# A change to a kernel

A Trainium2 kernel in Tile. Each change is traced through the code before it is run; then its result is given, and at the end why.

## The inputs

From the reference program:

~~~python
D_MODEL = 1024
BATCH = 1
SEQ = 256
DEPTH = 1
CHUNK = 64
CONV_K = 4
GDN_HEADS = D_MODEL // 128
GDN_DK = 128
GDN_DV = 128
GDN_QK = GDN_HEADS * GDN_DK
GDN_V = GDN_HEADS * GDN_DV
GDN_CONV_CH = 2 * GDN_QK + GDN_V
SSD_P = 64
SSD_HEADS = D_MODEL // SSD_P
SSD_G = 2
SSD_N = 128
SSD_INNER = SSD_HEADS * SSD_P
SSD_BC = SSD_G * SSD_N
SSD_CONV_CH = SSD_INNER + 2 * SSD_BC
MIX_WIDTH = GDN_V + SSD_INNER
IN_WIDTH = GDN_CONV_CH + GDN_V + 2 * GDN_HEADS + SSD_INNER + SSD_CONV_CH + SSD_HEADS
N_EXPERTS = 32
TOP_K = 4
D_FF = D_MODEL
SWIGLU_ALPHA = 1.702
SWIGLU_LIMIT = 7.0
EXPERT_BLOCK = 128
EPS = 1e-6
kernel_name = "hybrid_gdn_ssd_moe_adaln_block"
_first_inputs = setup_inputs
_narrow_inputs = setup_inputs
~~~

The reference program's inputs, by name, type and shape:

~~~text
x: float32 [1, 256, 1024]
c: float32 [1, 1024]
ada_w: float32 [1, 1024, 6144]
ada_b: float32 [1, 6144]
norm1_g: float32 [1, 1024]
norm2_g: float32 [1, 1024]
w_in: float32 [1, 1024, 6688]
gdn_conv_w: float32 [1, 4, 3072]
gdn_a_log: float32 [1, 8]
gdn_dt_bias: float32 [1, 8]
gdn_norm_g: float32 [1, 128]
ssd_conv_w: float32 [1, 4, 1536]
ssd_conv_b: float32 [1, 1536]
ssd_a_log: float32 [1, 16]
ssd_dt_bias: float32 [1, 16]
ssd_d: float32 [1, 16]
ssd_norm_g: float32 [1, 1024]
w_out: float32 [1, 2048, 1024]
router_w: float32 [1, 1024, 32]
router_b: float32 [1, 32]
moe_w_gu: float32 [1, 32, 1024, 2048]
moe_b_gu: float32 [1, 32, 2048]
moe_w_down: float32 [1, 32, 1024, 1024]
moe_b_down: float32 [1, 32, 1024]
final_g: float32 [1024]
~~~

## The kernel

This version passes the check below. Parts that the changes do not touch are left out, as marked.

~~~python
from contextlib import ExitStack, nullcontext
import concourse.bass as bass
import concourse.tile as tile
from concourse import mybir
from concourse._compat import with_exitstack
import concourse._compat as _compat
def _warn_once_fixed(msg, *args, **kwargs):
    pass
_compat.warn_once_per_call_stack = _warn_once_fixed
_compat.log.warn_once_per_call_stack = _warn_once_fixed
try:
    import concourse.bass as _b
    _b.log.warn_once_per_call_stack = _warn_once_fixed
except Exception:
    pass
FT = mybir.dt.float32
I32 = mybir.dt.int32
BF = mybir.dt.bfloat16
FR = mybir.dt.float32r
AF = mybir.ActivationFunctionType
OP = mybir.AluOpType
PSUM = bass.MemoryType.PSUM
AX = mybir.AxisListType
D = 1024
KT = D // 128
SEQ = 256
NH = 8
NS = 16
NE = 32
EPS = 1e-6
CAP = 64
XCAP = 32
XMAX = (SEQ - CAP) // XCAP
RING = 5
SLOTS = ("g", "odd", "c", "w", "s1", "yh", "yl", "even", "xd", "s2", "s3", "w", "w", "w", "w", "hh", "hl", "wh", "wl",
         "xT")
@with_exitstack
def trunk_kernel(ctx: ExitStack, tc: tile.TileContext, x, c, ada_w, ada_b, norm1_g, norm2_g, w_in,
# ... lines 39 to 42 left out
    V, S, T, G = nc.vector, nc.scalar, nc.tensor, nc.gpsimd
    dbg = dbg or {}
    def dump(name, ap):
        if name in dbg:
            nc.gpsimd.dma_start(dbg[name], ap)
    const = ctx.enter_context(tc.tile_pool(name="const", bufs=1))
    ring = ctx.enter_context(tc.tile_pool(name="ring", bufs=1, reuse_waits="tile"))
    front = ExitStack()
    gd = front.enter_context(tc.tile_pool(name="gdn", bufs=1))
    fr = front.enter_context(tc.tile_pool(name="front", bufs=1))
    fc = front.enter_context(tc.tile_pool(name="frontc", bufs=1))
    ps = front.enter_context(tc.tile_pool(name="psum", bufs=1, space=PSUM))
    ps2 = front.enter_context(tc.tile_pool(name="psum2", bufs=1, space=PSUM))
    def slot(tag, name, dt=FT, size=2048):
        return ring.tile([128, size], dt, name=name, tag=tag, bufs=RING if tag == "w" else 1)
    def load(src, shape, tag="w", after=None, chain=False):
        w = slot(tag, "w")
        n = 1
        for s in shape:
            n *= s
        v = w[:, :n]
        if len(shape) == 2:
            v = v.rearrange("p (a b) -> p a b", a=shape[0])
        with tc.issue_after(after.ins) if after else nullcontext():
            ins = nc.sync.dma_start(v, src)
        return (v, ins) if chain else v
    def pmm():
        return ps2.tile([128, 512], FT, name="mm", tag="mm", bufs=2)
    def pg():
        return ps.tile([128, 512], FT, name="g", tag="g", bufs=4)
    def piv():
        return ps2.tile([128, 2, 512], FT, name="iv", tag="iv", bufs=1)
    def ts(t):
        return slice(t * 128, t * 128 + 128)
    crows = fc.tile([8, 128], FT)
    nc.sync.dma_start(crows, c.rearrange("o (a p) -> (o a) p", p=128))
    ROW = {}
    def load_rows(tile_, col0, queue, what):
        r = 0
        for name, ap, n in what:
            queue.dma_start(tile_[r:r + n], ap.rearrange("o (a p) -> (o a) p", p=128))
            ROW[name] = col0 + r
            r += n
    rows = fc.tile([56, 128], FT)
    load_rows(rows, 0, nc.sync, (("n1", norm1_g, 8), ("ab", ada_b, 48)))
    xt = const.tile([128, 2, D], FT)
# ... lines 89 to 94 left out
    def part(tag, off, shape):
        if tag not in parts:
            parts[tag] = slot(tag, "t_" + tag)
        n = 1
        for d in shape:
            n *= d
        v = parts[tag][:, off:off + n]
        names = "abcd"[:len(shape)]
        return v if len(shape) == 1 else v.rearrange("p (" + " ".join(names) + ") -> p " + " ".join(names),
                                                     **{k: d for k, d in zip(names[1:], shape[1:])})
    BC = part("s3", 0, [4, SEQ])
    whs, wls = slot("wh", "whs", FR), slot("wl", "wls", FR)
    nth = {}
    def turn(name, n=2):
        nth[name] = (nth.get(name, -1) + 1) % n
        return nth[name]
    taken = [0]
    def tmp(n, dt=FT):
        taken[0] += n
        v = scratch[:, taken[0] - n:taken[0]]
        return v if dt is FT else v.bitcast(dt)
    ji = tmp(128, I32)
    G.iota(ji, pattern=[[1, 128]], base=0, channel_multiplier=-1)
# ... lines 118 to 121 left out
    rows2 = const.tile([48, 128], FT)
    load_rows(rows2, 64, nc.gpsimd, (("n2", norm2_g, 8), ("scb", ssd_conv_b, 12), ("sng", ssd_norm_g, 8),
                                     ("gng", gdn_norm_g, 1), ("fg", final_g.rearrange("(o d) -> o d", o=1), 8)))
    wbd = fc.tile([128, KT, 32], FT)
    nc.gpsimd.dma_start(wbd[:, :, 0:16], w_in[:, :, 4096:4112].rearrange("o (k p) n -> p (o k) n", p=128))
    nc.gpsimd.dma_start(wbd[:, :, 16:32], w_in[:, :, 6672:6688].rearrange("o (k p) n -> p (o k) n", p=128))
    prow = fc.tile([1, 96], FT)
    r0 = 0
    PR = {}
# ... lines 131 to 139 left out
    rw = fc.tile([128, KT, NE], FT)
    nc.gpsimd.dma_start(rw, router_w.rearrange("o (k p) e -> p (o k) e", p=128))
    g1b = fc.tile([128, D], FT)
    g2p = {cap: const.tile([128, D * cap // 128], FT, name=f"g2p{cap}") for cap in (CAP, XCAP)}
    ident = const.tile([128, 128], FT)
    V.tensor_scalar(ident, ji, 0.0, None, op0=OP.is_equal)
    incl = fc.tile([128, 128], FT)
    V.tensor_scalar(incl, ji, 0.0, None, op0=OP.is_ge)
    after_r = fc.tile([128, 128], FR, name="after")
    V.tensor_scalar(after_r, ji, 0.0, None, op0=OP.is_lt)
    after = after_r.bitcast(FT)
    before = fc.tile([128, 128], FT)
    V.tensor_scalar(before, ji, 0.0, None, op0=OP.is_gt)
    ones_r = fc.tile([128, 128], FR, name="ones")
    V.tensor_scalar(ones_r, ji, 0.0, 1.0, op0=OP.mult, op1=OP.add)
    ones = ones_r.bitcast(FT)
    half_r = fc.tile([128, 2, 128], FR, name="half")
# ... lines 157 to 161 left out
    colc = fc.tile([128, 4], FT)
# ... lines 163 to 166 left out
    quarter = fc.tile([128, 128], FT)
# ... lines 168 to 174 left out
    l64f = const.tile([128, 64], FT)
# ... lines 176 to 180 left out
    incl64 = fc.tile([128, 64], FT)
    V.tensor_tensor(incl64, l64f, s64f, op=OP.is_ge)
    id64 = fc.tile([128, 64], FT)
# ... lines 184 to 186 left out
    after_br = fc.tile([128, 128], FR, name="afterb")
# ... lines 188 to 193 left out
    for b in (1, 2, 4, 8, 16, 32):
        V.tensor_scalar(lvl, x64f, float(b), None, op0=OP.is_ge)
        m = fc.tile([128, 64], FT, name=f"mls{b}")
        V.scalar_tensor_tensor(m, x64f, float(2 * b), lvl, op0=OP.is_lt, op1=OP.mult)
        mls[b] = m
        if b == 1:
            m1sl = fc.tile([128, 64], FT)
            V.tensor_tensor(m1sl, m, incl64, op=OP.mult)
        V.tensor_tensor(m, m, lt64, op=OP.mult)
    def rsqrt(v, shape, pool, name):
        y = pool.tile(shape, FT, name=name + "y")
        t = pool.tile(shape, FT, name=name + "t")
        yi = y.bitcast(I32)
        V.tensor_scalar(yi, v.bitcast(I32), 1, None, op0=OP.logical_shift_right)
        V.tensor_scalar(yi, yi, -1.0, float(0x5F3759DF), op0=OP.mult, op1=OP.add)
        for it in range(3):
            V.tensor_tensor(t, y, y, op=OP.mult)
            V.scalar_tensor_tensor(t, t, -0.5, v, op0=OP.mult, op1=OP.mult)
            V.scalar_tensor_tensor(y, t, 1.5, y, op0=OP.add, op1=OP.mult)
        return y
    cact = fc.tile([128, KT], FT)
    cth = fc.tile([128, KT], FT)
# ... lines 216 to 220 left out
    cols = fc.tile([128, 128], FT)
    def to_cols(r, n, c0):
        p = pg()
        T.transpose(p[:, :n], r[:n], ident[:n, :n])
        V.tensor_copy(cols[:, c0:c0 + n], p[:, :n])
    to_cols(rows, 56, 0)
    def col(name, n):
        return cols[:, ROW[name]:ROW[name] + n]
    def row_bcast(p, r, n, start):
        src, r = (rows2[:37], r - 64) if r >= 64 else (rows[:56], r)
        m = src.shape[0]
        for i in range(n):
            T.matmul(p[:, ts(i)], ident[:m, r + i:r + i + 1].to_broadcast([m, 128]), src,
                     start=start, stop=start or i == n - 1)
    A1 = fc.tile([128, KT], FT)
    sh1 = fc.tile([128, KT], FT)
    A2 = const.tile([128, KT], FT)
    sh2 = const.tile([128, KT], FT)
    def run_all(gen):
        for _ in gen:
            pass
    units, issued, done, oacc = [], [0], [0], []
    class Job:
        def __init__(self, unit, i):
            self.unit, self.i = unit, i
# ... lines 246 to 259 left out
        def mm(self, part):
            self.unit.mm(self, part)
        def post(self):
            self.unit.post(self)
    class Win:
        def __init__(self, c0, *use):
            self.c0, self.use = c0, use
            self.jobs = [Job(self, i) for i in range(2)]
        def load(self):
            self.w = load(win_src[:, :, self.c0:self.c0 + 256], [KT, 256])
        def half(self, i):
            return self.w[:, :, ts(i)]
        def shaped(self, v):
            return v.rearrange("p (k m) -> p k m", k=KT)
        def mm(self, job, part):
            wh, wl = self.shaped(job.wh), self.shaped(job.wl)
            if part == 0:
                job.p = pmm()[:, :SEQ]
            for k in range(part * KT // 2, (part + 1) * KT // 2):
                for j, (a, b) in enumerate(((wh, 0), (wh, 1), (wl, 0))):
                    T.matmul(job.p, a[:, k], hs[b][:, k], start=(k == 0 and j == 0), stop=(k == KT - 1 and j == 2))
        def post(self, job):
            self.use[job.i](job.p)
    class Ada:
        def __init__(self, c0, finish):
            self.c0, self.finish = c0, finish
            self.jobs = []
        def load(self):
            self.w = load(ada_src[:, :, self.c0:self.c0 + 256], [KT, 256])
        def run(self, tensor=True):
            a = self.a = part("c", (0, 256, 1536, 1792)[turn("adas", 4)], [256])
            if tensor:
# ... lines 292 to 297 left out
                S.activation(a, p[:, :256], AF.Copy)
            else:
                V.tensor_scalar(a, self.w[:, 0], cact[:, 0:1], None, op0=OP.mult)
                for k in range(1, KT):
                    V.scalar_tensor_tensor(a, self.w[:, k], cact[:, k:k + 1], a, op0=OP.mult, op1=OP.add)
                    if k % 2 and k < KT - 1:
                        yield
                if self.rows:
# ... lines 306 to 308 left out
                    V.tensor_tensor(self.parts[:, 1], a, self.parts[:, 0], op=OP.subtract)
            self.over = quarter if tensor else ones
            self.w = None
            issue(self.n + 1 + RING)
    def ada_cols(u, dst):
        p = pg()
        for i in range(2):
            T.matmul(p[:, i:i + 1], u.a[:, ts(i)], u.over[:, 0:1], start=True, stop=True)
        V.tensor_tensor(dst, p[:, 0:2], col("ab", 48)[:, u.c0 // 128:u.c0 // 128 + 2], op=OP.add)
    def ada_rows(u, dst):
        p = pg()
        for i in range(2):
            T.matmul(p[:, :256], ones_r, u.parts[:, i], start=(i == 0), stop=(i == 1))
        for d, r in dst:
            V.tensor_tensor(d, d, p[r, :256], op=OP.add)
    class Wout:
        def __init__(self, nn, kp):
            self.nn, self.kp = nn, kp
            self.jobs = [Job(self, i) for i in range(2)]
        def load(self):
            self.w = load(wout_src[:, 4 * self.kp:4 * self.kp + 4, self.nn * 512:self.nn * 512 + 512], [4, 512])
        def half(self, i):
            return self.w[:, 2 * i:2 * i + 2]
        def shaped(self, v):
            return v.rearrange("p (k m) -> p k m", k=2)
        def mm(self, job, t):
            wh, wl = self.shaped(job.wh), self.shaped(job.wl)
            k0 = 4 * self.kp + 2 * job.i
            if k0 == 0 and t == 0:
                if self.nn:
                    oacc.append([pmm(), pmm()])
                else:
                    p2 = piv()
                    oacc.append([p2[:, 0], p2[:, 1]])
            for i in range(2):
                k = k0 + i
                y = [v[:, k % 8] for v in (ygs if k < 8 else yss)]
                for j, (a, b) in enumerate(((0, wh), (0, wl), (1, wh))):
                    T.matmul(oacc[self.nn][t], y[a][:, ts(t)], b[:, i], start=(k == 0 and j == 0),
                             stop=(k == 15 and j == 2))
        def post(self, job):
            if self.kp == 3 and job.i == 1:
                residual(self.nn)
    def issue(n):
        while issued[0] < min(n, len(units)):
            units[issued[0]].load()
            issued[0] += 1
    def fill():
# ... lines 357 to 361 left out
        def between():
            if sums:
                try:
                    next(sums[0][0])
                except StopIteration:
                    late.append([1, sums.pop(0)[1]])
        for j in jobs:
# ... lines 369 to 375 left out
            yield
            while late and late[0][0] <= 0:
                late.pop(0)[1].finish()
            for x in late:
                x[0] -= 1
            n += 1
            if n < len(real):
                real[n].split()
            if n >= 6 and n % 2 == 0 and chores:
                with tc.issue_after(real[n].last.ins):
                    chores.pop(0)()
# ... lines 387 to 392 left out
    def finish_ada(kind, c0, dst):
        u = Ada(c0, None)
        u.rows = kind is ada_rows
        u.finish = lambda: kind(u, dst)
        return u
    pieces = []
# ... lines 399 to 410 left out
    def conv(p, wc, bias, dst):
        acc = part("c", 1024 + turn("cacc") * SEQ, [SEQ])
        S.activation(acc, p, AF.Identity, bias=(0.0 if bias is None else bias), scale=wc(3))
        for s in (1, 2, 3):
            V.scalar_tensor_tensor(acc[:, s:], p[:, :SEQ - s], wc(3 - s), acc[:, s:], op0=OP.mult, op1=OP.add)
        th = part("c", 512 + turn("cth") * SEQ, [SEQ])
        S.activation(th, acc, AF.Tanh)
        if len(dst.shape) == 3:
            th, acc = (v.rearrange("p (c l) -> p c l", l=64) for v in (th, acc))
        V.scalar_tensor_tensor(dst, th, 1.0, acc, op0=OP.add, op1=OP.mult)
    def gate2(p, dst):
        th = part("c", 512 + turn("cth") * SEQ, [SEQ])
        S.activation(th, p, AF.Tanh, scale=0.5)
        if len(dst.shape) == 3:
            th, p = (v.rearrange("p (c l) -> p c l", l=64) for v in (th, p))
        V.scalar_tensor_tensor(dst, th, 1.0, p, op0=OP.add, op1=OP.mult)
    held = {}
    def hold(key, make):
        if key not in held:
            held[key] = make()
        return held[key]
    def pair_tile(pr, name):
        return part(("even", "odd")[pr % 2], ("kT", "qT", "vT", "zp").index(name) * 512, [4, 2, 64])
    def gdn_win(pr, kind):
        base = {"kT": 1024, "qT": 0, "vT": 2048, "zp": 3072}[kind]
        def use(hp):
            ct = (base + 256 * pr) // 128 + hp
            def f(p):
                dst = pair_tile(pr, kind)[:, :, hp]
                if kind == "zp":
                    gate2(p, dst)
                else:
                    conv(p, lambda j: cwg[:, j * 24 + ct:j * 24 + ct + 1], None, dst)
            return f
        return Win(base + 256 * pr, use(0), use(1))
    def ssd_win(c0, dst):
        def use(i):
            ct = (c0 - 5136) // 128 + i
            return lambda p: conv(p, lambda j: cws[:, j * 12 + ct:j * 12 + ct + 1], cbs[:, ct:ct + 1], dst(i))
        return Win(c0, use(0), use(1))
    def gate_tile(qd):
        return part("even", (3, 2, 0, 1)[qd] * 512, [2, SEQ])
    def ssd_gate(qd):
        def use(i):
            return lambda p: gate2(p, gate_tile(qd)[:, i])
        return Win(4112 + 256 * qd, use(0), use(1))
    def xT_(i):
        return hold("xT", lambda: slot("xT", "xT").rearrange("p (i m) -> p i m", i=8))[:, i]
    pairs = [[gdn_win(pr, kind) for kind in ("kT", "qT", "vT", "zp")] for pr in range(4)]
    xbc = [ssd_win(6160 + 256 * b, lambda i, b=b: BC[:, 2 * b + i]) for b in range(2)]
    xbc += [ssd_win(5136 + 256 * b, lambda i, b=b: xT_(2 * b + i)) for b in range(4)]
    order = pairs[0] + pairs[1] + xbc[0:2] + pairs[2] + xbc[2:4] + pairs[3] + xbc[4:6]
    order += [ssd_gate(qd) for qd in range(4)]
# ... lines 464 to 467 left out
    for i, u in enumerate(order):
        units.append(u)
        if i >= 4 and pieces:
            units.append(pieces.pop(0))
    for i, u in enumerate(units):
# ... lines 473 to 475 left out
    ss1 = fc.tile([128, 2], FT)
# ... lines 477 to 504 left out
    cwg = fc.tile([128, 96], FT)
# ... lines 506 to 508 left out
    cws = fc.tile([128, 48], FT)
# ... lines 510 to 512 left out
    cbs = fc.tile([128, 12], FT)
    V.tensor_scalar(cbs, col("scb", 12), 0.5, None, op0=OP.mult)
    gng = fc.tile([128, 1], FT)
    V.tensor_scalar(gng, col("gng", 1), 0.5, None, op0=OP.mult)
    sng = fc.tile([128, 8], FT)
    V.tensor_scalar(sng, col("sng", 8), 0.5, None, op0=OP.mult)
    pb = fc.tile([128, 96], FT)
# ... lines 520 to 522 left out
    def halves(dst, src):
        sv = src.rearrange("p (i h) -> p i h", h=2)
        V.tensor_copy(dst[0:64], sv[0:64, :, 0])
        V.tensor_copy(dst[64:128], sv[64:128, :, 1])
    alh = fc.tile([128, 4], FT)
    halves(alh, pb[:, PR["al"]])
    dbh = fc.tile([128, 4], FT)
    halves(dbh, pb[:, PR["db"]])
    dcol = fc.tile([128, 8], FT)
    halves(dcol, pb[:, PR["sd"]])
    nal = fc.tile([128, 4], FT)
    S.activation(nal, alh, AF.Exp)
    V.tensor_scalar(nal, nal, -1.0, None, op0=OP.mult)
    nals = fc.tile([128, 16], FT)
# ... lines 537 to 543 left out
    for k in range(KT):
        for j, (a, b) in enumerate(((0, 0), (0, 1), (1, 0))):
            T.matmul(p[0:32, :SEQ], wbh[:, a, k], hs[b][:, k], start=(k == 0 and j == 0), stop=(k == KT - 1 and j == 2))
    bd = fr.tile([32, 4, 2, 64], FT, name="bd", tag="otmp", bufs=2)
    for hp in range(2):
# ... lines 549 to 552 left out
    sp = fc.tile([128, 48], FT)
    beta = fc.tile([128, 4, 4], FT)
# ... lines 555 to 567 left out
    ab_ = fc.tile([128, 48], FT)
    V.scalar_tensor_tensor(ab_, sp, -1.0, sp, op0=OP.mult, op1=OP.max)
    ee = fc.tile([128, 48], FT)
    S.activation(ee, ab_, AF.Exp, scale=-1.0)
    s1 = fc.tile([128, 48], FT)
# ... lines 573 to 575 left out
    s2 = fc.tile([128, 48], FT)
    V.tensor_tensor(s2, s1, s1, op=OP.mult)
    pl = fc.tile([128, 48], FT)
# ... lines 579 to 583 left out
    gg = fc.tile([128, 4, 4], FT)
# ... lines 585 to 587 left out
    sa = fc.tile([128, 2, 16], FT)
    V.tensor_tensor(sa, dtt, nals[:, None, :].to_broadcast([128, 2, 16]), op=OP.mult)
    gg2 = fc.tile([128, 2, 4, 4], FR)
    sa2 = fc.tile([128, 2, 2, 16], FR)
# ... lines 592 to 598 left out
    kd = fc.tile([128, 4, 4], FT)
    cd = fc.tile([128, 2, 4, 4], FT)
    dec0 = fc.tile([128, 16], FT)
# ... lines 602 to 617 left out
    def bc64(m):
        return m[:, None, :].to_broadcast([128, 4, 64])
    def c4(v):
        return v.rearrange("p (c l) -> p c l", c=4)
    def gdn_pair(pr):
# ... lines 623 to 637 left out
        DT = part("g", 512, [4, 64])
        S.activation(DT, c4(pd[:, :256]), AF.Exp)
        V.tensor_tensor(DT, DT, bc64(incl64), op=OP.mult)
        kk = gd.tile([128, 4], FT, name="kk", bufs=2)
        V.tensor_scalar(kk, pd[:, 256:260], EPS, None, op0=OP.add)
        rk = rsqrt(kk, [128, 4], gd, "rk")
        rinv = gd.tile([128, 4], FT, name="rinv", bufs=2)
        V.tensor_tensor(rinv, kk, rk, op=OP.mult)
        aa = gd.tile([128, 4], FT, name="aa", bufs=2)
# ... lines 647 to 650 left out
        def scores(p, r):
            for ch in range(4):
                for hp in range(2):
                    T.matmul(p[hp * 64:hp * 64 + 64, ch * 64:ch * 64 + 64], kT[:, ch, hp], r[:, ch, hp],
                             start=True, stop=True)
# ... lines 656 to 658 left out
        N = part("s3", 1024, [4, 64])
# ... lines 660 to 662 left out
        Q = Qb[pr % 2]
        eg = gd.tile([128, 4, 2, 64], FT, name="eg")
# ... lines 665 to 696 left out
        def each(f):
            for i in range(2):
                for bank, hp in ((0, 0), (1, 1), (0, 1), (1, 0)):
                    f(bank, 2 * bank + i, slice(hp * 64, hp * 64 + 64), i)
        XZ = part("s2", 0, [2, 2, 2, 64])
        p = piv()
        each(lambda bk, ch, s, i: T.matmul(p[s, bk, i * 64:i * 64 + 64], N1[s, ch], id64[s],
                                           start=True, stop=True))
        idb = id64[:, None, None, :].to_broadcast([128, 2, 2, 64])
# ... lines 706 to 709 left out
        for b in (2, 4, 8, 16, 32):
            Y = part("g", 1024, [4, 64])
            p = piv()
            each(lambda bk, ch, s, i: T.matmul(p[s, bk, i * 64:i * 64 + 64], N[s, ch], XZ[s, bk, 0, i],
                                               start=True, stop=True))
            V.tensor_tensor(Y.rearrange("p (b i) l -> p b i l", b=2),
# ... lines 716 to 720 left out
            if b < 32:
                each(lambda bk, ch, s, i: T.matmul(p[s, bk, i * 64:i * 64 + 64], XZ[s, bk, 1, i], Y[s, ch],
                                                   start=True, stop=True))
            each(lambda bk, ch, s, i: T.matmul(p[s, bk, 128 + i * 64:128 + i * 64 + 64], Y[s, ch],
                                               XZ[s, bk, 1, i], start=True, stop=True))
            if b < 32:
                xv = XZ.rearrange("p b x i l -> p b (x i l)")
                V.tensor_tensor(xv, xv, p[:, :, 0:256], op=OP.subtract)
            else:
                for hp in range(2):
                    s = slice(hp * 64, hp * 64 + 64)
# ... lines 732 to 737 left out
        for ch in range(4):
            if ch:
# ... lines 740 to 742 left out
                R = part("g", 1664 + ch % 2 * 128, [128])
                V.tensor_tensor(R, Vr[:, ch], p[:, :128], op=OP.subtract)
                yield
            else:
                R = Vr[:, 0]
# ... lines 748 to 752 left out
            if ch < 3:
# ... lines 754 to 758 left out
                if ch:
                    for hp in range(2):
                        V.scalar_tensor_tensor(S2[:, hp], St[:, hp], cd[:, hp, ch, pr:pr + 1],
                                               pS[:, hp, :128], op0=OP.mult, op1=OP.add)
                else:
                    V.tensor_copy(S2, pS[:, :, :128])
            T.matmul(pO[:, ts(ch)], vt, Q[:, ch], start=True, stop=(ch == 0))
# ... lines 766 to 772 left out
        osq = gd.tile([128, 4, 128], FT, name="osq", tag="eg")
# ... lines 774 to 779 left out
        vv = gd.tile([128, 4], FT, name="vv", bufs=2)
# ... lines 781 to 796 left out
    def run(gen, upto, steps):
        left = 2 * (upto - done[0])
        owed = 0.0
        for _ in gen:
            owed += left / steps
            while owed >= 1:
                next(filler, None)
                owed -= 1
        while done[0] < upto:
            next(filler)
        next(filler, None)
    bias3 = const.tile([96, 3 * D], BF)
    bf = tmp(D)[:96]
    chores = []
    def gate_chore(dst, c0):
        chores.append(lambda: nc.gpsimd.dma_start(dst, ada_b[:, c0:c0 + dst.shape[1]].to_broadcast(list(dst.shape))))
    def bias_load(i, src):
        chores.append(lambda: nc.gpsimd.dma_start(bf[32 * i:32 * i + 32], src))
    def bias_part(j):
        def f():
            bp = fr.tile([96, D], BF, name=f"bias{j}", tag="otmp", bufs=2)
            V.tensor_copy(bp, bf)
            if j < 2:
                V.tensor_tensor(bf, bf, bp, op=OP.subtract)
            for i in range(3):
                nc.scalar.dma_start(bias3[32 * j:32 * j + 32, i * D:i * D + D], bp[32 * i:32 * i + 32])
        chores.append(f)
# ... lines 824 to 838 left out
    def ssd():
# ... lines 840 to 844 left out
        CB = part("s1", 0, [4, 128])
# ... lines 846 to 863 left out
        for g in range(2):
            hs_ = slice(8 * g, 8 * g + 8)
            xe = gd.tile([128, 8, 64], FT, name="xe", tag="eg")
# ... lines 867 to 873 left out
        for qd in range(4):
# ... lines 875 to 878 left out
            for t in range(2):
# ... lines 880 to 886 left out
                Gm = fr.tile([128, 4, 128], FT, name="Gm", tag="otmp", bufs=2)
# ... lines 888 to 918 left out
            if qd % 2:
# ... lines 920 to 924 left out
                s4 = gd.tile([128, 2], FT, name="s4")
# ... lines 926 to 942 left out
    rwA = fc.tile([128, KT, NE], FT)
# ... lines 944 to 947 left out
    ccol = fc.tile([NE, 1], FT)
    V.tensor_copy(ccol, p[:NE, 0:1])
    crow = fc.tile([128, NE], FT)
    def router_row():
        p = pg()
        T.transpose(p[:, :NE], ccol.to_broadcast([NE, 128]), ident[:NE, :NE])
        V.tensor_tensor(crow, p[:, :NE], pb[:, PR["rb"]], op=OP.add)
    dump("g1b", g1b)
    dump("A2", A2)
    id3 = const.tile([96, NE], BF)
    for j in range(3):
        V.tensor_copy(id3[32 * j:32 * j + 32], ident[0:NE, 0:NE])
    slots = {}
    for cap in (CAP, XCAP):
        slots[cap] = const.tile([128, 128], FT, name=f"slots{cap}")
        for i in range(128 // cap):
            V.tensor_copy(slots[cap][:, i * cap:i * cap + cap], l64f[:, :cap])
    odd = const.tile([128, 2], FT, name="odd")
# ... lines 966 to 968 left out
    ss2 = fc.tile([128, 2, 2], FT)
    late = {}
    def residual(n):
# ... lines 972 to 975 left out
        x1T, plg = late["x1T"], late["plg"]
        for t in range(2):
            o = fr.tile([128, 512], FT, name="otmp", tag="otmp", bufs=2)
            V.tensor_tensor(o, oacc[n][t], g1b[:, ns], op=OP.mult)
            V.tensor_tensor(xt[:, t, ns], xt[:, t, ns], o, op=OP.add)
            S.activation(o, xt[:, t, ns], AF.Square, accum_out=ss2[:, t, n:n + 1])
            p = pg()
            for i in range(4):
                T.transpose(p[:, ts(i)], xt[:, t, n * 512 + i * 128:n * 512 + (i + 1) * 128], ident)
            S.activation(x1T[:, 4 * n:4 * n + 4, ts(t)], c4(p), AF.Copy)
            for k in range(4 * n, 4 * n + 4):
                late["last"] = T.matmul(plg[:, n * 64 + t * 32:n * 64 + t * 32 + 32], x1T[:, k, ts(t)], rwA[:, k],
                                        start=(k == 4 * n), stop=(k == 4 * n + 3))
    run(ssd(), 60, 24)
    for _ in filler:
        pass
    plg = late["plg"]
    dump("x1", xt)
    s2s = fc.tile([128, 2], FT)
    V.tensor_reduce(s2s, ss2, op=OP.add, axis=AX.X)
    V.tensor_scalar(s2s, s2s, 1.0 / D, EPS, op0=OP.mult, op1=OP.add)
    rs2 = rsqrt(s2s, [128, 2], const, "n2s")
    def rt(name, n=NE, pool=fc):
        return pool.tile([128, 2, n], FT, name=name)
    lg = rt("lg")
    for t in range(2):
        V.scalar_tensor_tensor(lg[:, t], plg[:, t * 32:t * 32 + 32], rs2[:, t:t + 1], crow, op0=OP.mult, op1=OP.add)
        V.scalar_tensor_tensor(lg[:, t], plg[:, 64 + t * 32:96 + t * 32], rs2[:, t:t + 1], lg[:, t],
                               op0=OP.mult, op1=OP.add)
    m8 = fc.tile([128, 2, 8], FT)
    for t in range(2):
        V.max(m8[:, t], lg[:, t])
    thr = m8[:, :, 3:4].to_broadcast([128, 2, NE])
    gt = rt("gt", pool=const)
    V.tensor_tensor(gt, lg, m8[:, :, 0:1].to_broadcast([128, 2, NE]), op=OP.subtract)
    S.activation(gt, gt, AF.Exp)
    sel = rt("sel")
    V.tensor_tensor(sel, lg, thr, op=OP.is_gt)
    ngt = fc.tile([128, 2], FT)
    V.tensor_reduce(ngt, sel, op=OP.add, axis=AX.X)
    eqs = rt("eqs")
    V.tensor_tensor(eqs, lg, thr, op=OP.is_equal)
    eq = rt("eq")
    V.tensor_copy(eq, eqs)
    V.tensor_tensor(eq[:, :, 0:1], eq[:, :, 0:1], ngt[:, :, None], op=OP.add)
    cum = rt("cum")
    for t in range(2):
        V.tensor_tensor_scan(cum[:, t], ones[:, :NE], eq[:, t], 0.0, op0=OP.mult, op1=OP.add)
    V.scalar_tensor_tensor(eqs, cum, 4.0, eqs, op0=OP.is_le, op1=OP.mult)
    V.tensor_tensor(sel, sel, eqs, op=OP.add)
    p = pg()
    T.matmul(p[:, 0:32], before, sel[:, 0], start=True, stop=True)
    T.matmul(p[:, 32:64], before, sel[:, 1], start=True, stop=False)
    T.matmul(p[:, 32:64], ones, sel[:, 0], start=False, stop=True)
    for t in range(2):
        T.matmul(p[0:32, 64:96], ones[:, 0:32], sel[:, t], start=(t == 0), stop=(t == 1))
    pos = rt("pos", pool=const)
    V.scalar_tensor_tensor(pos, p[:, :64].rearrange("p (t e) -> p t e", t=2), 1.0, sel, op0=OP.add, op1=OP.mult)
    V.tensor_scalar(pos, pos, -1.0, None, op0=OP.add)
    V.tensor_tensor(gt, gt, sel, op=OP.mult)
    den = fc.tile([128, 2], FT)
    V.tensor_reduce(den, gt, op=OP.add, axis=AX.X)
    V.reciprocal(den, den)
    V.tensor_tensor(gt, gt, den[:, :, None].to_broadcast([128, 2, NE]), op=OP.mult)
    dump("lg", lg)
    dump("gt", gt)
    dump("pos", pos)
    nblk = fc.tile([1, NE], I32)
    V.tensor_scalar(nblk, p[0:1, 64:96], float(CAP), float(XCAP - 1 - CAP), op0=OP.max, op1=OP.add)
    xblk = const.tile([1, NE], I32)
    V.tensor_scalar(xblk, nblk, XCAP.bit_length() - 1, None, op0=OP.arith_shift_right)
    front.close()
    mk = ctx.enter_context(tc.tile_pool(name="moe", bufs=2, reuse_waits="tile"))
    pm = ctx.enter_context(tc.tile_pool(name="pmoe", bufs=1, space=PSUM, reuse_waits="tile"))
    pa = ctx.enter_context(tc.tile_pool(name="pacc", bufs=1, space=PSUM, reuse_waits="tile"))
    gu_src = moe_w_gu.rearrange("o e (k p) n -> p (o e) k n", p=128)
    dn_src = moe_w_down.rearrange("o e (k p) n -> p (o e) k n", p=128)
    pacc = [pa.tile([128, 2, 512], FT, name=f"acc{t}") for t in range(2)]
    def pw(tag="pw"):
        return pm.tile([128, 512], FT, name=tag, tag=tag)
    seq = [(e, i) for e in range(n_static) for i in range(12)]
    W, fetched = {}, [None]
    def fetch(n):
        while len(W) < min(n, len(seq)):
            e, i = seq[len(W)]
            src = gu_src[:, e, i] if i < 8 else dn_src[:, e, 2 * i - 16:2 * i - 14]
            W[e, i], fetched[0] = load(src, [2 * D] if i < 8 else [2, D], SLOTS[len(W) % len(SLOTS)], fetched[0], True)
    class Block:
        def __init__(self, e, cap=CAP):
            self.e, self.cap = e, cap
            self.parts = 128 // cap
            self.wid = D // self.parts
            self.nt = self.wid // 128
        def rows(self, j):
            return slice(j * self.cap, (j + 1) * self.cap)
        def cols(self, j):
            return slice(j * self.wid, (j + 1) * self.wid)
        def pick(self, pcol, gcol):
            self.P = mk.tile([128, 2, CAP], FT, name="P")[:, :, :self.cap]
            self.PG = mk.tile([128, 2, 128], FT, name="PG")
            sl = slots[self.cap]
            for t in range(2):
                V.tensor_scalar(self.P[:, t], sl[:, :self.cap], pcol(t), rs2[:, t:t + 1], op0=OP.is_equal, op1=OP.mult)
                V.tensor_scalar(self.PG[:, t], sl, pcol(t), gcol(t), op0=OP.is_equal, op1=OP.mult)
        def gather(self):
            p = pw()
            for t in range(2):
                for h in range(self.parts):
                    T.matmul(p[self.rows(h), :self.wid], self.P[:, t], xt[:, t, self.cols(h)],
                             start=(t == 0), stop=(t == 1))
            self.xg = mk.tile([128, 512], FT, name="xg", tag="ye", bufs=1)[:, :self.wid]
            S.activation(self.xg, p[:, :self.wid], AF.Copy)
        def features(self):
            p = pw()
            nt, cap = self.nt, self.cap
            for i in range(nt):
                T.transpose(p[:, ts(i)], self.xg[:, ts(i)], ident)
            self.xe = xe = mk.tile([128, KT, CAP], FT, name="xe")[:, :, :cap]
            for k in range(KT):
                c0 = k % nt * 128 + k // nt * cap
                V.tensor_scalar(xe[:, k], p[:, c0:c0 + cap], A2[:, k:k + 1], sh2[:, k:k + 1], op0=OP.mult, op1=OP.add)
            p = pw("pU")
            for t in range(2):
                T.transpose(p[:, ts(t)], self.PG[:, t], ident)
            pt = p[:, :256].rearrange("p (t m) -> p t m", t=2)
            if self.parts == 2:
                QT = mk.tile([128, 2, 128], FR, name="QT", bufs=3)
                V.tensor_scalar(QT, pt, 0.0, None, op0=OP.is_gt)
                self.QT = [QT, QT]
            else:
                self.QT = [mk.tile([128, 2, 128], FR, name=f"QT{i}", bufs=1) for i in range(2)]
                for i in range(2):
                    V.tensor_scalar(self.QT[i], pt, 0.0, odd[:, i:i + 1], op0=OP.is_gt, op1=OP.mult)
            self.gs = mk.tile([128, 1], FT, name="gs", bufs=3)
            V.tensor_reduce(self.gs, p[:, :256], op=OP.add, axis=AX.X)
        def gate_up(self):
            e, wid = self.e, self.wid
            self.pG = pw("pG")[:, :wid]
            self.pU = pw("pU")[:, :wid]
            idcol = id3[:, e:e + 1].to_broadcast([96, self.cap])
            quads = [(pp[self.rows(j)], o + j * wid) for pp, o in ((self.pG, 0), (self.pU, D))
                     for j in range(self.parts)]
            for dst, o in quads:
                T.matmul(dst, idcol, bias3[:, o:o + wid], start=True, stop=False)
            for k in range(KT):
                for dst, o in quads:
                    self.last = T.matmul(dst, self.xe[:, k], W[e, k][:, o:o + wid], start=False, stop=(k == KT - 1))
        def swiglu(self):
            self.ga = ga = mk.tile([128, 512], FT, name="ga", bufs=1)[:, :self.wid]
            V.tensor_scalar(ga, self.pG, 7.0, None, op0=OP.min)
            th = mk.tile([128, 512], FT, name="th", bufs=1)[:, :self.wid]
            S.activation(th, ga, AF.Tanh, scale=0.851)
            up = mk.tile([128, 512], FT, name="up", bufs=1)[:, :self.wid]
            V.tensor_scalar(up, self.pU, 7.0, -7.0, op0=OP.min, op1=OP.max)
            V.scalar_tensor_tensor(ga, th, 1.0, ga, op0=OP.add, op1=OP.mult)
            V.scalar_tensor_tensor(ga, up, 1.0, ga, op0=OP.add, op1=OP.mult)
        def hidden(self):
            p = pw("pG")
            for i in range(self.nt):
                T.transpose(p[:, ts(i)], self.ga[:, ts(i)], ident)
            self.hT = mk.tile([128, 4, 128], FT, name="hTe", bufs=1)[:, :self.nt]
            S.activation(self.hT, p[:, :self.wid].rearrange("p (i m) -> p i m", i=self.nt), AF.Copy, scale=0.5)
        def down(self):
            e, wid = self.e, self.wid
            self.pY = pY = pw("pY" if self.cap == CAP else "pw")[:, :wid]
            idcol = id3[:, e:e + 1].to_broadcast([96, self.cap])
            for n in range(self.parts):
                T.matmul(pY[self.rows(n)], idcol, bias3[:, 2 * D + n * wid:2 * D + (n + 1) * wid],
                         start=True, stop=False)
            for k in range(KT):
                for n in range(self.parts):
                    T.matmul(pY[self.rows(n)], self.hT[:, k % self.nt, self.rows(k // self.nt)],
                             W[e, 8 + k // 2][:, k % 2, self.cols(n)], start=False, stop=(k == KT - 1))
        def result(self):
            wid = self.wid
            ye = mk.tile([128, 512], FT, name="ye", tag="ye", bufs=1)[:, :wid]
            V.scalar_tensor_tensor(ye, self.pY, self.gs, g2p[self.cap], op0=OP.mult, op1=OP.mult)
            self.yh = mk.tile([128, 512], FR, name="yh", bufs=1)[:, :wid]
            S.activation(self.yh, ye, AF.Copy)
            self.yl = mk.tile([128, 512], FR, name="yl", bufs=1)[:, :wid]
            V.tensor_tensor(self.yl, ye, self.yh, op=OP.subtract)
        def scatter(self):
            for t in range(2):
                for n in range(self.parts):
                    c = n * self.wid
                    half_ = slice(c // 512 * 64, c // 512 * 64 + 64)
                    dst = pacc[t][:, c // 512, c % 512:c % 512 + self.wid]
                    for part in (self.yh, self.yl):
                        T.matmul(dst, self.QT[n % 2][half_, t], part[half_], start=False,
                                 stop=part is self.yl, skip_group_check=True)
    GROUP = 4
    def extra_blocks(e):
        return nc.values_load_multi_w_load_instructions(xblk[0:1, e:min(e + GROUP, NE)], min_val=0, max_val=XMAX)
    fetch(len(SLOTS))
    with tc.issue_after(late["last"].ins):
        for t in range(2):
            for n in range(2):
                T.matmul(pacc[t][:, n], ident, xt[:, t, n * 512:n * 512 + 512], start=True, stop=True)
    cur = Block(0)
    cur.pick(lambda t: pos[:, t, 0:1], lambda t: gt[:, t, 0:1])
    cur.gather()
    nxs = extra_blocks(0)[1]
    cur.features()
    prev = None
    def extra_block(e, pc):
        V.tensor_scalar(pc, pc, float(XCAP), None, op0=OP.subtract)
        blk = Block(e, XCAP)
        blk.pick(lambda t: pc[:, t], lambda t: gt[:, t, e:e + 1])
        blk.gather()
        blk.features()
        blk.gate_up()
        blk.swiglu()
        blk.hidden()
        blk.down()
        blk.result()
        blk.scatter()
    for e in range(n_static):
        fetch(12 * e + len(SLOTS))
        nxt = Block(e + 1) if e + 1 < n_static else None
        if nxt:
            nxt.pick(lambda t: pos[:, t, e + 1:e + 2], lambda t: gt[:, t, e + 1:e + 2])
        pc = mk.tile([128, 2, 1], FT, name="pc")
        V.tensor_scalar(pc, pos[:, :, e:e + 1], float(XCAP - CAP), None, op0=OP.add)
        if e and e % GROUP == 0:
            nxs = extra_blocks(e)[1]
        nx = nxs[e % GROUP]
        with tc.If(nx > 0):
            extra_block(e, pc)
        with tc.If(nx > 1):
            with tc.For_i(1, nx, 1):
                extra_block(e, pc)
        if prev:
            prev.result()
        cur.gate_up()
        cur.swiglu()
        if prev:
            with tc.issue_after(cur.last.ins):
                prev.scatter()
        if nxt:
            with tc.issue_after(cur.last.ins):
                nxt.gather()
        cur.hidden()
        if nxt:
            nxt.features()
        cur.down()
        prev = cur
        cur = nxt
    if prev:
        prev.result()
        prev.scatter()
    fgb = slot("w", "fgb")[:, :D]
    for n in range(2):
        p = pw()
        row_bcast(p, ROW["fg"] + 4 * n, 4, True)
        S.activation(fgb[:, n * 512:(n + 1) * 512], p, AF.Copy)
    o2 = out.rearrange("b (t p) d -> p (b t) d", p=128)
    junk = slot("w", "junk")[:, :D]
    for t in range(2):
        a = pacc[t].rearrange("p n d -> p (n d)")
        ss = mk.tile([128, 1], FT, name=f"fss{t}", bufs=1)
        S.activation(junk, a, AF.Square, accum_out=ss)
        V.tensor_scalar(ss, ss, 1.0 / D, EPS, op0=OP.mult, op1=OP.add)
        rf = rsqrt(ss, [128, 1], mk, f"rf{t}")
        o = slot("w", "o")[:, :D]
        for n in range(2):
            ns = slice(n * 512, n * 512 + 512)
            V.scalar_tensor_tensor(o[:, ns], a[:, ns], rf, fgb[:, ns], op0=OP.mult, op1=OP.mult)
            nc.sync.dma_start(o2[:, t, ns], o[:, ns])
_INS = ['x', 'c', 'ada_w', 'ada_b', 'norm1_g', 'norm2_g', 'w_in', 'gdn_conv_w', 'gdn_a_log', 'gdn_dt_bias',
        'gdn_norm_g', 'ssd_conv_w', 'ssd_conv_b', 'ssd_a_log', 'ssd_dt_bias', 'ssd_d', 'ssd_norm_g', 'w_out',
        'router_w', 'router_b', 'moe_w_gu', 'moe_b_gu', 'moe_w_down', 'moe_b_down', 'final_g']
_OUTS = [((1, 256, 1024), 'float32')]
def kernel(**inputs):
    import numpy as _np
    import concourse.bacc as _bacc
    from concourse.bass_utils import run_bass_kernel_spmd as _run
    nc = _bacc.Bacc("TRN2", target_bir_lowering=False, num_devices=1)
    arrays, args = {}, []
    for name in _INS:
        a = _np.ascontiguousarray(inputs[name])
        arrays[f"in_{name}_dram"] = a
        args.append(nc.dram_tensor(f"in_{name}_dram", a.shape, mybir.dt.from_np(a.dtype), kind="ExternalInput").ap())
    for i, (shape, dtype) in enumerate(_OUTS):
        dt = mybir.dt.from_np(_np.dtype(dtype))
        args.append(nc.dram_tensor(f"out_{i}_dram", shape, dt, kind="ExternalOutput").ap())
    with tile.TileContext(nc) as tc:
        trunk_kernel(tc, *args)
    r = _run(nc, [arrays], core_ids=[0])
    return r.results[0]["out_0_dram"]
~~~

## The check

Each version is built for the chip and then run in the instruction-level simulator with its race detector on. The run must end, and the outputs must be finite and agree with the reference within bounds. A version can fail by a data race, a semaphore race, a deadlock, NaN or inf, wrong values, a read of memory that it has not written, or a refusal by the build. The simulator fills memory that was never written with NaN and refuses most reads of bytes that still belong to an earlier tile. Tile gives a tile its slot at its first write; tiles of one tag take their slots in the order in which the code first writes them, while other ready work may be reordered; a deadlock over slots is found when the kernel is built.

## Change 1, to the kernel above

~~~diff
--- before.py
+++ after.py
@@ -1173,9 +1173,7 @@
                 T.matmul(pacc[t][:, n], ident, xt[:, t, n * 512:n * 512 + 512], start=True, stop=True)
     cur = Block(0)
     cur.pick(lambda t: pos[:, t, 0:1], lambda t: gt[:, t, 0:1])
-    cur.gather()
     nxs = extra_blocks(0)[1]
-    cur.features()
     prev = None
     def extra_block(e, pc):
         V.tensor_scalar(pc, pc, float(XCAP), None, op0=OP.subtract)
@@ -1206,6 +1204,9 @@
                 extra_block(e, pc)
         if prev:
             prev.result()
+        else:
+            cur.gather()
+            cur.features()
         cur.gate_up()
         cur.swiglu()
         if prev:
~~~

### Trace

1. The diff has two hunks.
 - Hunk 1 removes `cur.gather()` and `cur.features()` for `Block(0)` from before the expert loop. They touch tags `P` and `PG` (reads), `pw` and `pU` in PSUM, `ye` (as `xg`), `xe`, `QT` and `gs`.
 - Hunk 2 adds `else:` under `if prev:` in the loop, with the same two calls. They are now traced at e = 0, after `nxt.pick`, the `pc` tile, both `tc.If` regions and the inner `tc.For_i`, and before `cur.gate_up()`. No shape or index changes.

2. Are names and data present at the new place? `prev` is None only at e = 0, since the loop ends with `prev = cur`. So `cur` is `Block(0)` in the `else` branch, and its `self.P` and `self.PG` were assigned by `cur.pick` before the loop. `self.xe`, `self.QT` and `self.gs` are set by `features()` before `cur.gate_up()` reads `self.xe`. `pc` is still computed from `pos`, which is unaffected. Each attribute has its writer first, so no unwritten read arises here.

3. Slot counts: `mk` is made with `bufs=2`, and `mk.tile([128, 2, CAP], FT, name="P")` and `mk.tile(..., name="PG")` give no override, so each tag has two slots. `pm` is made with `bufs=1`, so `pw`, `pU`, `pG` and `pY` have one slot each. `QT` and `gs` have three. `ye` has one.

4. The earlier order at e = 0, for tag `P`:
 - `cur.pick` writes P#0 (slot 0), `cur.gather` reads it, and it is released.
 - `nxt.pick` writes P#1 (slot 1).
 - The `extra_block` under `nx > 0` writes P#2, which takes slot 0.
 - The `extra_block` in the loop writes P#3, which takes slot 0 after P#2 is gathered.
 PG goes the same way, with `features` as the last reader. It closes because P#0 has no reader left.

5. The new order at e = 0, for tag `P`:
 - `cur.pick` writes P#0 (slot 0). Its reader, the matmul on `self.P[:, t]` in `cur.gather`, is now traced below the `If` regions.
 - `nxt.pick` writes P#1 (slot 1). Its reader, `nxt.gather()`, is traced after `cur.gate_up()`.
 - `blk.pick` in the first `If` writes P#2. Both slots are held by tiles whose only readers come later in the code.
 PG has the same count: PG#0 waits for `cur.features`, PG#1 for `nxt.features`, and PG#2 is asked for inside the `If`.

6. Can the scheduler rescue this by raising `cur.gather()` above the `If`? Its inputs P#0 and `xt` are ready, so this must be tested. Its first write goes to `p = pw()`, tag `pw`, one slot. `blk.gather()` and `blk.features()` inside the `If` regions also write `pw` tiles, and they come earlier in the code. Tiles of one tag are first written in code order, so the `pw` tile of `cur.gather` follows those of the extra block. The body of an `If` is also one unit, so nothing from outside can enter between `blk.pick` and `blk.gather`.

7. The cycle is therefore: the write of P#2 needs slot 0 or 1; slot 0 needs the matmuls of `cur.gather`; those need their `pw` tile; that tile comes after the `pw` tile of `blk.gather`; and `blk.gather` reads P#2. Slot 1 gives no exit, because `nxt.gather` takes a `pw` tile later still, with an `issue_after(cur.last.ins)` edge behind `cur.gate_up`. Whether the branch is taken at run time does not matter, since slots are assigned while building.

8. Middle trip, e = 5: `cur` was gathered and featured in trip 4, so P and PG of `cur` are free, `nxt` holds one slot and the extra block takes the other. It holds. Last trip: `nxt` is None, so even fewer are held. Only e = 0 has three live picks. The value of `n_static` is set in a line left out; with two or more experts `nxt` exists at e = 0, and the loop's handling of `nxt` and `GROUP` points to that.

9. Other tags at e = 0: `xe` now goes extra, extra, `cur`, with no tile held across the `If`. `QT` and `gs` have three slots and hold none before the `If`. `ye` is taken by `xg` and later by `result`, in a consistent order. The ring weights `W[0, k]` are read by the extra block and then by `cur.gate_up`, as before. No added fault is found there, and the scatters keep their operands.

10. Weighing: the arithmetic of block 0 would be the same, so wrong values are not expected. The slot cycle on `P`, repeated on `PG`, does not depend on data or timing and is met while scheduling, before any simulation. The forecast is a deadlock over slots found by the build.

Verdict before the run: it deadlocks (chance of passing: 4 in 100).

### Result

The version deadlocked.

~~~text
DeadlockException: Deadlock detected!
Tile pY_5640 (needed by I-5641, InstMatmult from kernel.py::1143) is waiting for a slot of tag 'pY' (without tag= or offset=, a tile's tag is its name) of pool 'pmoe' (bufs=1); all of that tag's slots are held by pY_5110.
Tile pc_5689 (needed by I-5690, InstTensorScalarPtr from kernel.py::1196) is waiting for a slot of tag 'pc' (without tag= or offset=, a tile's tag is its name) of pool 'moe' (bufs=2); all of that tag's slots are held by pc_4615, pc_5159.
Tile P_4619 (needed by I-4617, BassTileConditionalBlock from kernel.py::1200) is waiting for a slot of tag 'P' (without tag= or offset=, a tile's tag is its name) of pool 'moe' (bufs=2); all of that tag's slots are held by P_4562, P_4609.
Tile w_5129 (needed by I-5130, InstDMACopy from kernel.py::67) is waiting for a slot of tag 'g' of pool 'ring' (bufs=1); all of that tag's slots are held by w_4518.
If the tiles on a line above must be live at the same time, raise bufs= for their tag or give some of them another tag.
  line 1262, in kernel: with tile.TileContext(nc) as tc:
~~~

## Trying a fix

Steps 5 to 7 found this fault: `P_4562` and `P_4609` are the picks of `Block(0)` and `nxt`, and `P_4619` is the pick inside the `If`. The repair moves `nxt.pick` below both `If` regions, which frees one slot of `P` and of `PG` without new space.

~~~diff
--- before.py
+++ after.py
@@ -1191,6 +1191,4 @@
         fetch(12 * e + len(SLOTS))
         nxt = Block(e + 1) if e + 1 < n_static else None
-        if nxt:
-            nxt.pick(lambda t: pos[:, t, e + 1:e + 2], lambda t: gt[:, t, e + 1:e + 2])
         pc = mk.tile([128, 2, 1], FT, name="pc")
         V.tensor_scalar(pc, pos[:, :, e:e + 1], float(XCAP - CAP), None, op0=OP.add)
@@ -1203,4 +1201,6 @@
             with tc.For_i(1, nx, 1):
                 extra_block(e, pc)
+        if nxt:
+            nxt.pick(lambda t: pos[:, t, e + 1:e + 2], lambda t: gt[:, t, e + 1:e + 2])
         if prev:
             prev.result()
~~~

At e = 0 only `Block(0)` holds `P` and `PG` across the regions, so each extra block gets the other slot, and `nxt.pick` takes it afterwards. Later trips enter with both slots free or being freed. `QT` and `gs` counts stay within three, and no tile is added, so the space total is unchanged. A small risk remains in the new order of `pw` and `pick` around the conditional regions; the arithmetic does not change, so a pass is expected. Chance of passing: 90 in 100.

The patched version passed the check.

The run confirms that the build now places the slots and that the outputs stay within bounds, in the simulator and not on a chip. The patch cures the fault and keeps the move of block 0's calls. It orders more than needed: only e = 0 lacked a slot, yet in every trip with a `nxt` its pick now follows both `If` regions. No other printed place needs mending.

## Why change 1 failed

The rule that decides the case is the check's own: tiles of one tag are first written in the order in which the code writes them. It binds the one-slot tag `pw`, so `cur.gather()` cannot rise above an extra block that writes `pw` earlier in the code.

Before the change, `cur.gather()` and `cur.features()` stood ahead of the loop, so block 0's `P` and `PG` had no reader left when the first `If` was reached.

On a chip. The build stops while the instructions are being ordered, so no program exists and nothing reaches a chip.

The trace in hindsight. The forecast was right. Steps 5, 6 and 7 decided it and hold. The message does not name `PG`, so step 10's "repeated on `PG`" is likely by the same count but not shown. Step 8 rested on the unprinted value of `n_static`; the result settles that `nxt` exists at e = 0, since two picks are already held before the conditional block. The trace did not foresee the further waits on `pY`, `pc` and `g`. The patched version passed with their lines untouched, so they were no separate cause. Step 8 had also confined the shortage to e = 0, which a narrower repair could have used.

To carry over. When a tile's last reader is moved below a conditional block that allocates one tile from the same tag, as here, count the tiles still unread when the block is reached, plus that one, against `bufs`. Then check whether a tag that both the reader and the block write, here `pw`, keeps it from being scheduled earlier.
